# A change to a kernel

A Trainium2 kernel in raw Bass. Each change is traced through the code before it is run; then its result is given, and at the end why.

## The inputs

From the reference program:

~~~python
D_MODEL = 1024
BATCH = 1
SEQ = 512
DEPTH = 1
CHUNK = 64
HEAD_DIM = 64
N_HEADS_FOX = 8
N_HEADS_CHUNK = 8
WIDTH_FOX = N_HEADS_FOX * HEAD_DIM
WIDTH_CHUNK = N_HEADS_CHUNK * HEAD_DIM
LEFT_CHUNKS = 8
BAND_CHUNKS = LEFT_CHUNKS + 1
REL_CLIP = 128
Q_BLOCK = 128
D_FF = 2816
CONV_WIDTH = 3
LN_EPS = 1e-5
N_MOD = 6
PROJ_SIZES = (WIDTH_FOX, WIDTH_FOX, WIDTH_FOX, N_HEADS_FOX,
              WIDTH_CHUNK, WIDTH_CHUNK, WIDTH_CHUNK, D_MODEL, D_MODEL)
PROJ_COLS = sum(PROJ_SIZES)
DEPTH_2 = 2
N_MIXERS = 2
N_META = 16
N_HEADS = 16
QK_NOPE_DIM = 64
QK_ROPE_DIM = 32
QK_HEAD_DIM = QK_NOPE_DIM + QK_ROPE_DIM
V_HEAD_DIM = 64
Q_LORA_RANK = 384
KV_LORA_RANK = 256
ROPE_THETA = 10000.0
POOL_WINDOWS = (2, 4, 8, 16)
N_POOL_GROUPS = len(POOL_WINDOWS)
POOL_GROUP_DIM = D_MODEL // N_POOL_GROUPS
NORM_EPS = 1e-6
N_MLA_LAYERS = len(range(0, DEPTH_2, N_MIXERS))
N_POOL_LAYERS = DEPTH_2 - N_MLA_LAYERS
_drawn_inputs = setup_inputs
def setup_inputs(seed=0):
    out = dict(first_inputs(seed))
    for name, value in second_inputs(seed + 1).items():
        if name != "x":
            out[name + "_2"] = value
    return out
def setup_inputs(seed=0):
    import zlib
    import numpy as np
    out = dict(_drawn_inputs(seed))
    spreads = {}
    factors = {'rel_bias': 2.98, 'conv_b': 5.038, 'b_ada': 2.886, 'ffn_conv_b_2': 5.217}
    for name, (base, spread) in spreads.items():
        noise = np.random.default_rng([zlib.crc32(name.encode()), seed]).standard_normal(out[name].shape)
        drawn = base * np.exp(spread * noise) if base else spread * noise
        out[name] = __import__('jax').numpy.asarray(drawn.astype(out[name].dtype))
    for name, factor in factors.items():
        out[name] = (out[name] * factor).astype(out[name].dtype)
    return out
~~~

## The kernel

This version passes the check below. Parts that the changes do not touch are left out, as marked.

~~~python
from contextlib import ExitStack
import concourse.bass as bass
from concourse import mybir
P = 128
D = 1024
KD = D // P
S1 = 512
META = 16
S2 = S1 + META
H1 = 8
H2 = 16
FF = 2816
KF = FF // P
QB = 128
RQ, RKV = 384, 256
NOPE, ROPE = 64, 32
# ... lines 17 to 29 left out
ds = bass.ds
STAGES = [
# ... lines 32 to 43 left out
BATCH = {
# ... lines 45 to 52 left out
NB = {name: b for name, b, _ in STAGES}
FULL0, FREE0, _f, _u = {}, {}, 0, [0, 0, 0, 0]
def tiles_in(name, k, before=None):
# ... lines 56 to 61 left out
FREE_END = list(_u)
# ... lines 63 to 69 left out
ATT = {
# ... lines 71 to 90 left out
def program(nc, xT, meta, stream, ada, vecs, consts, rel, rope, yT):
    with ExitStack() as ctx:
        def sb(name, cols, dt=F32):
            return ctx.enter_context(nc.sbuf_tensor(name, [P, cols], dt))
        def region(*tensors):
            with ExitStack() as over:
                return [over.enter_context(nc.sbuf_tensor(n, [P, c], dt)) for n, c, dt in tensors]
        def sem(name):
            return ctx.enter_context(nc.semaphore(name))
# ... lines 100 to 104 left out
        work = sb("work", 4 * S2)
        RS = sb("RS", S2)
# ... lines 107 to 110 left out
        ones = sb("ones", P)
# ... lines 112 to 117 left out
        (m_out,) = region(("m_out", KD * S2, F32))
# ... lines 119 to 145 left out
        PS = ctx.enter_context(nc.psum_tensor("PS", [P, 4, 2 * 512], F32))
        w_in = [sem(f"w_in{i}") for i in range(RING)]
        w_hi_ok, w_lo_ok, w_used = sem("w_hi_ok"), sem("w_lo_ok"), sem("w_used")
        full = sem("full")
        free = [sem(f"free{i}") for i in range(4)]
        x_in, cst_in, set_up = sem("x_in"), sem("cst_in"), sem("set_up")
        ada_in = [sem(f"ada_in{i}") for i in range(4)]
        ada_used, ada_mm, cond_ok = sem("ada_used"), sem("ada_mm"), sem("cond_ok")
# ... lines 154 to 159 stand in the diff
        dve, act, pool = sem("dve_step"), sem("act_step"), sem("pool_step")
        f_z, f_e, f_ln, f_ok = sem("f_z"), sem("f_e"), sem("f_ln"), sem("f_ok")
        q_ok, v_ok = sem("q_ok"), sem("v_ok")
        tab_in, zero_ok, kr_ok, rope_hi = sem("tab_in"), sem("zero_ok"), sem("kr_ok"), sem("rope_hi")
        rope_lo = sem("rope_lo")
        stg_hi, stg_lo, rel_in, rel_ok = sem("stg_hi"), sem("stg_lo"), sem("rel_in"), sem("rel_ok")
        s_full, nmax_ok, p_ok, d_ok = sem("s_full"), sem("nmax_ok"), sem("p_ok"), sem("d_ok")
        pt_full, pt_hi, pt_lo, pv_done = sem("pt_full"), sem("pt_hi"), sem("pt_lo"), sem("pv_done")
        o_hi, o_lo = sem("o_hi"), sem("o_lo")
        g_ok, a_ok, m_ok, mh_ok, ml_ok = sem("g_ok"), sem("a_ok"), sem("m_ok"), sem("mh_ok"), sem("ml_ok")
        y_ok, c_ok, s_ok, mid_ok, midh_ok, midl_ok = (
            sem(s) for s in ("y_ok", "c_ok", "s_ok", "mid_ok", "midh_ok", "midl_ok"))
        out_done = sem("out_done")
        def x1(k):
            return X[:, k * S2 + META:(k + 1) * S2]
        def ht(t, k, n=S1):
            return t[:, k * S2:k * S2 + n]
        def v1(name, i):
            c = VEC[name]
            if isinstance(i, int):
                return vec[:, c + i:c + i + 1]
            return vec[:, ds(i + c, 1)]
# ... lines 182 to 188 left out
        def psum2(k):
            return PS[:, k, COL2:COL2 + S2]
        def psumT(k, T):
            return psum1(k) if T == S1 else psum2(k)
        def wait_tile(eng, name, bi, i, g=0):
            n, end, _ = BATCH[name][bi]
            if i == n - 1:
                eng.wait_ge(w_used, g * NB[name] + (BLK0[name] + end + 1 + RING))
            else:
                per = sum(x[0] - 1 for x in BATCH[name])
                own = sum(x[0] - 1 for x in BATCH[name][:bi])
                eng.wait_ge(full, g * per + (FULL0[name] + own + i + 1))
        def wait_out(eng, name, bi, i, g=0):
            eng.wait_ge(free[(BATCH[name][bi][2] + i) % 4], free_before(name, bi, i, g) + 2)
        def out_sem(name, bi, i):
            return free[(BATCH[name][bi][2] + i) % 4]
        class Chain:
            def __init__(self, eng, s):
                self.eng, self.s, self.base, self.k, self.g, self.per = eng, s, 0, 0, None, 0
            def done(self, ins):
                ins.then_inc(self.s, 1)
                self.k += 1
            def wait(self):
                n = self.base + self.k
                self.eng.wait_ge(self.s, n if self.g is None else self.g * self.per + n)
# ... lines 214 to 218 left out
        def over_pairs(eng, pairs, U, step, chain=None, per=0):
# ... lines 220 to 308 left out
        def _(pe):
            cnt_ = {"sq": 0, "norm": 0}
# ... lines 311 to 313 left out
            def spans(T):
                return [(0, S1, 0)] if T == S1 else [(0, HALF2, COL2), (HALF2, S2, COL2)]
            def mm3(out, w_h, w_l, x_h, x_l, cuts, start, stop):
                last = None
                for i, (w, x) in enumerate(((w_l, x_h), (w_h, x_l), (w_h, x_h))):
                    for a, b, c0 in cuts:
                        last = pe.matmul(out[:, c0 + a:c0 + b], w, x[:, a:b], start=start and i == 0,
# ... lines 321 to 324 left out
            def batch(name, bi, g, n, blocks, tiles, kks, cols, x, T, h_ready=None, w_tile=None):
                done = 0
                for bi_, b in enumerate(blocks):
# ... lines 328 to 330 left out
                    for m in range(tiles):
                        if bi_ == 0:
                            begin(name, bi, m, g)
                        for k in range(kk):
# ... lines 335 to 338 left out
                            last = mm3(PS[:, m, :], wtile(w_hi, slot, k, m, cols), wtile(w_lo, slot, k, m, cols),
# ... lines 340 to 345 left out
            def norm(n, T, ready, mean, src, four=0):
                if mean:
                    first = 3 if four else 0
                    for k in range(first, n):
                        if four and k == first:
                            pe.wait_ge(x4_ok, four)
                        elif ready is not None:
                            pe.wait_ge(ready[0], ready[1] + k + 1)
                        x = ht(m_out, 0) if four and k == first else src(k)
                        for a, b, c0 in spans(T):
                            last = pe.matmul(PS[:, 1, c0 + a:c0 + b], ones[:, :], x[:, a:b],
                                             start=k == first, stop=k == n - 1)
                    last.then_inc(n_mean, 1)
                if cnt_["norm"]:
                    pe.wait_ge(n_rs, cnt_["norm"])
                cnt_["norm"] += 1
                for k in range(n):
                    cnt_["sq"] += 1
                    pe.wait_ge(n_sq, cnt_["sq"])
                    for a, b, c0 in spans(T):
                        last = pe.matmul(PS[:, 0, c0 + a:c0 + b], ones[:, :], ht(work, k % (4 if mean else 2), T)[:, a:b],
                                         start=k == 0, stop=k == n - 1)
                    last.then_inc(n_sq_used, 1)
            def hx(T):
                return lambda k: (ht(H_hi, k, T), ht(H_lo, k, T))
            def attention(kind):
                tiles, keys, T, pairs, c0, u0, p0 = ATT[kind]
# ... lines 373 to 410 left out
                def turn_over(p, w):
# ... lines 412 to 416 left out
                    for j in range(i + 1):
                        k0, kn = keys[j]
                        o = 512 * (w % 2) + j * qn
                        last = pe.transpose(PS[0:kn, 2, o:o + qn], pb[0:qn, k0:k0 + kn], ident[0:qn, 0:qn])
                    last.then_inc(pt_full, 1)
                def outputs(p, par, late):
# ... lines 423 to 427 left out
                    for j in range(n):
# ... lines 429 to 437 left out
                        for n_, (l, r) in enumerate(((vl, sh), (vh, sl), (vh, sh))):
                            last = pe.matmul(
# ... lines 440 to 442 left out
                    last.then_inc(pv_done, 1)
# ... lines 444 to 471 left out
            def ada_turn(c):
                pe.wait_ge(ada_used, c * KD + (KD + 4))
                for m in range(KD):
                    last = pe.matmul(PS[:, 3, 512 + m:513 + m], ada_acc[:, m * P:(m + 1) * P], ones[:, 0:1],
                                     start=True, stop=True, skip_group_check=True)
                last.then_inc(ada_mm, 1)
# ... lines 478 to 483 left out
            with pe.Fori(0, 2) as g:
                for b in range(4):
                    slot = (BLK0["v"] + b) % RING
                    pe.wait_ge(w_lo_ok, g * 4 + (BLK0["v"] + b + 1 + RING))
                    for t in range(4):
                        if b == 0:
                            begin("v", 0, t, g)
                        for k in range(2):
# ... lines 492 to 494 left out
                            for j, (l, r) in enumerate(((H_lo, w_hi), (H_hi, w_lo), (H_hi, w_hi))):
                                last = pe.matmul(PS[:, t, 0:512], l[:, hs], r[:, wr],
                                                 start=kt == 0 and j == 0, stop=kt == 7 and j == 2)
                        if b == 3 and t < 3:
                            last.then_inc(full, 1)
                    last.then_inc(w_used, 1)
            for k in range(4):
                pe.wait_ge(free[k], FREE0["merge"][k] + 1)
# ... lines 503 to 521 left out
            def ffn(up, down, T, h0, mid0):
                with pe.Fori(0, 11) as g:
                    batch(up, 0, g, g * 4 + BLK0[up], range(4), 4, 2, 4, hx(T), T, h0)
                pe.wait_ge(midl_ok, mid0 + KF + 1)
                with pe.Fori(0, 2) as g:
                    batch(down, 0, g, g * 12 + BLK0[down], range(12), 4, DOWN_ROWS, 4,
                          lambda k: (ht(mid_hi, k, T), ht(mid_lo, k, T)), T)
            def norm_after(nxt, n, T, ready, mean, src, four=0):
# ... lines 530 to 535 stand in the diff
            norm_after("dqkv", KD, S1, (x_ok, 16), True, x1, 2)
            norm(KD, S2, None, False, None)
            batch("dqkv", 0, 0, BLK0["dqkv"], range(4), 4, 2, 4, hx(S2), S2, 16)
            batch("dqkv", 1, 0, BLK0["dqkv"], range(4, 6), 2, 4, 2, hx(S2), S2)
            norm_after("uq", 3, S2, None, False, None)
            norm(2, S2, None, False, None)
            pe.wait_ge(n_rs, cnt_["norm"])
            cx = lambda o: (lambda k: (ht(c_hi, o + k, S2), ht(c_lo, o + k, S2)))
            with pe.Fori(0, 2) as g:
                for b in range(4):
                    slot = (BLK0["uq"] + b) % RING
                    pe.wait_ge(w_lo_ok, g * 4 + (BLK0["uq"] + b + 1 + RING))
                    for j in range(2):
                        m = (2 * b + j) % 4
                        begin("uq", b, j, g)
                        for k in range(3):
                            pe.wait_ge(h_ok, 24 + k + 1)
                            xh, xl = cx(0)(k)
                            last = mm3(PS[:, m, :], wtile(w_hi, slot, k, j, 2), wtile(w_lo, slot, k, j, 2),
                                       xh, xl, spans(S2), k == 0, k == 2)
                        last.then_inc(full if j == 0 else w_used, 1)
            pe.wait_ge(h_ok, 29)
            for b in range(2):
                slot = (BLK0["uk"] + b) % RING
                pe.wait_ge(w_lo_ok, BLK0["uk"] + b + 1 + RING)
                for m in range(4):
                    begin("uk", b, m, 0)
                    for k in range(2):
                        xh, xl = cx(3)(k)
                        last = mm3(PS[:, m, :], wtile(w_hi, slot, k, m), wtile(w_lo, slot, k, m),
                                   xh, xl, spans(S2), k == 0, k == 1)
                    if m < 3:
                        last.then_inc(full, 1)
                last.then_inc(w_used, 1)
            for b in range(2):
                slot = (BLK0["uv"] + b) % RING
                pe.wait_ge(w_lo_ok, BLK0["uv"] + b + 1 + RING)
                for t in range(5):
                    begin("uv", b, t, 0)
                    t0 = KEYS2[t][0]
                    for k in range(2):
                        wr = slice(slot * BLK + k * 512, slot * BLK + k * 512 + 512)
                        cs = slice((3 + k) * S2 + t0, (3 + k) * S2 + t0 + P)
                        for j, (l, r) in enumerate(((c_lo, w_hi), (c_hi, w_lo), (c_hi, w_hi))):
                            last = pe.matmul(PS[:, t % 4, 0:512], l[:, cs], r[:, wr],
                                             start=k == 0 and j == 0, stop=k == 1 and j == 2)
                    if t < 4:
                        last.then_inc(full, 1)
                last.then_inc(w_used, 1)
            for k in range(4):
                pe.wait_ge(free[k], FREE0["wo"][k] + 1)
            attention("mla")["run"]()
            pe.wait_ge(o_lo, 16 + 1)
# ... lines 589 to 598 stand in the diff
                pe.wait_ge(w_lo_ok, BLK0["pool"] + b + 1 + RING)
                for m in range(4):
                    begin("pool", b, m, 0)
                    grp = m // 2
                    for k in range(2):
                        kt = (2 * b + grp) * 2 + k
                        pe.wait_ge(h_ok, 37 + kt + 1)
                        xh, xl = hx(S2)(kt)
                        last = mm3(PS[:, m, :], wtile(w_hi, slot, grp * 2 + k, m % 2, 2),
                                   wtile(w_lo, slot, grp * 2 + k, m % 2, 2), xh, xl, spans(S2), k == 0, k == 1)
# ... lines 609 to 620 stand in the diff
            def lower(n, slot):
                gp.wait_ge(w_hi_ok, n + 1)
                o = slice(slot * BLK, (slot + 1) * BLK)
                gp.tensor_tensor(w_lo[:, o], w_raw[:, o], w_hi[:, o].bitcast(F32), ALU.subtract)\
                  .then_inc(w_lo_ok, 1)
# ... lines 626 to 651 left out
            lower_blocks(BLK0["merge"] + RING, BLK0["wo"] + RING)
            gp.wait_ge(w_lo_ok, BLK0["wo"] + 2 * RING)
            for par, r in ((0, slice(64, 96)), (1, slice(32, 64))):
                gp.wait_ge(rope_hi, par + 1)
                gp.tensor_tensor(k2_lo[r, par * S2:(par + 1) * S2], kr[r, :],
                                 k2_hi[r, par * S2:(par + 1) * S2].bitcast(F32), ALU.subtract)\
                  .then_inc(rope_lo, 1)
            gp.wait_ge(rope_lo, 2)
            split_heads("mla")
# ... lines 661 to 667 stand in the diff
                act_.preload_act_table_set("natural_log_exp_and_others")
            def copy(out, in_, scale=1.0):
                return act_.activation(out, in_, ACT.Copy, scale=scale)
# ... lines 671 to 678 stand in the diff
                copy(w_hi[:, o], w_raw[:, o]).then_inc(w_hi_ok, 1)
            def stage(name, g=0, take=None):
                b = RING
                for bi, (_, end, _) in enumerate(BATCH[name]):
                    while b < end + RING:
                        upper(name, b, g)
                        b += 1
                    if take is not None:
                        take(bi)
                while b < NB[name] + RING:
                    upper(name, b, g)
                    b += 1
            def loop(name, turns, take=None, per=0):
                with act_.Fori(0, turns) as g:
                    chain.turn(g, per)
                    stage(name, g, None if take is None else lambda bi: take(g, bi))
                chain.end(turns)
            def norm(n, T, eps, src, ready, mean=False):
                if cnt_["t"]:
                    act_.wait_ge(h_ok, cnt_["t"])
                bufs = 4 if mean else 2
                for k in range(n):
                    if mean:
                        cnt_["xc"] += 1
                        act_.wait_ge(n_xc, cnt_["xc"])
                    else:
                        ready(k)
                    if k >= bufs:
# ... lines 707 to 712 stand in the diff
                                scale=1.0 / (n * P)).then_inc(n_ln, 1)
                act_.wait_ge(n_ln, cnt_["ln"])
                act_.activation(ht(work, 3, T), ht(work, 2, T), ACT.Exp, scale=-0.5).then_inc(n_r0, 1)
            def affine(gain, bias, n0):
# ... lines 717 to 722 stand in the diff
                    act_.wait_ge(t_ok, cnt_["t"])
                    copy(hi(k), ht(work, k % 2, T)).then_inc(t_hi, 1)
            def attention(kind):
                tiles, keys, T, pairs, c0, u0, p0 = ATT[kind]
# ... lines 727 to 730 left out
                def load_rel(p, par):
                    act_.dma_start(rel_raw[:, par * 256:(par + 1) * 256],
                                   rel[ds(p * 2 + par, 1)].rearrange("h p c -> p (h c)")).then_inc(rel_in, 16)
                def stage_head(p, par, j):
# ... lines 735 to 737 left out
                    if name == "v" and not (isinstance(p, int) and p0 + p + par == 0):
                        act_.wait_ge(pv_done, p * 4 + (4 * p0 + 2 * par))
                    copy(head_part(kind, name, par, 1), head_raw(kind, name, p, par)).then_inc(stg_hi, 1)
# ... lines 741 to 747 left out
                def weights(p, w):
# ... lines 749 to 758 left out
                    copy(dst[:, :].rearrange("p (j t) -> p j t", t=T)[:, 0:nj, q0:q0 + qn],
                         PS[:, 2, po:po + nj * qn].rearrange("p (j t) -> p j t", t=qn)).then_inc(pt_hi, 1)
                def take_out(p):
                    act_.wait_ge(pv_done, p * 4 + (4 * p0 + 6))
                    if mla:
                        copy(OK_hi[:, ds(p * S2 + SHIFT, S2)], PS[:, 3, 256:256 + S2]).then_inc(o_hi, 1)
                    else:
                        o = 8 if kind == "chunk" else 0
                        copy(O_split[:, ds(p * S1 + (o * S1 + SHIFT), S1)], PS[:, 3, 256:256 + S1]).then_inc(o_hi, 1)
                def stage(p, par, i):
                    if i < ns:
                        if kind == "chunk" and i == 0:
                            load_rel(p, par)
                        stage_head(p, par, i)
                def run(before=None, after=None):
                    def step(p, t, first, last):
# ... lines 775 to 782 left out
                        if par == 0:
                            stage(p, 1, i)
                        elif not last:
                            stage(p + 1, 0, i)
                        elif after is not None:
                            after["stage"](0, 0, i)
                        if t == 2 and not first:
                            take_out(p - 1)
                        elif t == 2 and before is not None:
                            before["last_out"]()
                    if before is None:
                        act_.wait_ge(pv_done, 4 * p0 + 2)
                        for i in range(ns):
                            stage(0, 0, i)
                    over_pairs(act_, pairs, U, step)
                    if after is None:
                        last_weights()
                        last_out()
                def last_weights():
                    weights(pairs - 1, U - 1)
# ... lines 803 to 809 stand in the diff
                        wait_tile(act_, up, 0, m, g)
                        c = layer * 8 * KF + 4 * m
                        act_.activation(ht(work, m, T), psumT(m, T), ACT.Identity,
                                        bias=v1("conv", g * 16 + (c + 3)), scale=v1("conv", g * 16 + (c + 2)))\
                            .then_inc(y_ok, 1)
                    for j in range(2):
                        wait_out(act_, up, 0, 2 * j, g)
                        act_.activation(ht(work, 2 * j, T), ht(work, 2 * j, T), ACT.Silu).then_inc(s_ok, 1)
                    for j in range(2):
                        act_.wait_ge(mid_ok, g * 2 + (mid0 + j + 1))
# ... lines 820 to 826 stand in the diff
            for b in range(RING):
                upper("forget", b)
            norm(KD, S1, 0, lambda k: ht(XC, k), None, True)
            split(KD, S1, lambda k: ht(H_hi, k))
            def take_forget(_):
                act_.wait_ge(f_z, 1)
                chain.done(act_.activation(work[0:8, 3 * S2:3 * S2 + S1], work[0:8, 3 * S2:3 * S2 + S1],
                                           ACT.Exp, scale=-1.0))
                chain.wait()
                act_.activation(work[0:8, 3 * S2:3 * S2 + S1], work[0:8, 3 * S2:3 * S2 + S1],
                                ACT.Ln, bias=1.0).then_inc(f_ln, 1)
            stage("forget", 0, take_forget)
            loop("qk", 4)
            loop("v", 2)
            act_.wait_ge(zero_ok, 4)
            for k in range(4):
                act_.wait_ge(free[k], FREE0["merge"][k] + 1)
# ... lines 844 to 846 left out
            def take_merge(g, bi):
                for m in range(4):
                    if bi in (0, 2):
# ... lines 850 to 854 left out
                        act_.activation(gate[:, m * S1:(m + 1) * S1], psum1(m), ACT.Sigmoid)\
                            .then_inc(out_sem("merge", bi, m), 1)
                    if bi == 3:
                        act_.wait_ge(a_ok, g * 4 + (4 + m + 1))
                        copy(mg_hi[:, ds((g * 4 + m) * S1, S1)], acc[:, m * S1:(m + 1) * S1]).then_inc(mh_ok, 1)
            loop("merge", 2, take_merge)
            log_and_exp()
            loop("out", 2)
            norm(KD, S1, 0, x1, None, True)
# ... lines 864 to 870 stand in the diff
            act_.dma_start(cos_t[:, :], rope[0]).then_inc(tab_in, 16)
            act_.dma_start(sin_t[:, :], rope[1]).then_inc(tab_in, 16)
            act_.wait_ge(x_in, 32)
            x2 = lambda k: ht(X, k, S2)
# ... lines 875 to 877 left out
            stage("dqkv")
# ... lines 879 to 883 left out
            def take_uq(g, bi):
                for j in range(2):
                    m = BATCH["uq"][bi][2] + j
                    wait_tile(act_, "uq", bi, j, g)
                    act_.activation(Q2[:, ds((g * 8 + (2 * bi + j)) * S2, S2)], psum2(m), ACT.Copy,
                                    scale=(NOPE + ROPE) ** -0.5).then_inc(q_ok, 1)
            loop("uq", 2, take_uq)
            def take_uk(bi):
                for m in range(4):
                    wait_tile(act_, "uk", bi, m)
                    copy(ht(K2, 4 * bi + m, S2), psum2(m)).then_inc(out_sem("uk", bi, m), 1)
            stage("uk", 0, take_uk)
            stage("uv")
            for k in range(4):
                act_.wait_ge(free[k], FREE0["wo"][k] + 1)
            act_.wait_ge(zero_ok, 8)
            act_.wait_ge(kr_ok, 2)
            for par, r in ((0, slice(64, 96)), (1, slice(32, 64))):
# ... lines 902 to 935 stand in the diff
            chain = Chain(v, dve)
            for k in range(4):
                v.sem_inc(free[k], 1)
            v.sem_inc(ada_used, 4)
# ... lines 940 to 944 left out
            def loop(turns, per, body):
                with v.Fori(0, turns) as g:
                    chain.turn(g, per)
                    body(g)
                chain.end(turns)
            def less_mean(n, T, src, xc):
                cnt_["mean"] += 1
                v.wait_ge(n_mean, cnt_["mean"])
                for k in range(n):
                    v.scalar_tensor_tensor(xc(k), psumT(1, T), -1.0 / (n * P), src(k), ALU.mult, ALU.add)\
                        .then_inc(n_xc, 1)
            def norm(n, T, eps, src=None, xc=None):
                if xc is not None:
                    less_mean(n, T, src, xc)
                cnt_["r0"] += 1
                a, b, r0 = ht(work, 0, T), ht(work, 1, T), ht(work, 3, T)
                rs = RS[:, 0:T]
                v.wait_ge(n_ln, cnt_["r0"])
                chain.done(v.tensor_scalar(b, psumT(0, T), 1.0 / (n * P), eps, ALU.mult, ALU.add))
                v.wait_ge(n_r0, cnt_["r0"])
                chain.done(v.scalar_tensor_tensor(a, r0, -0.5, r0, ALU.mult, ALU.mult))
                chain.wait()
                chain.done(v.tensor_tensor(a, a, b, ALU.mult))
                chain.wait()
                v.scalar_tensor_tensor(rs, a, 1.5, r0, ALU.add, ALU.mult).then_inc(n_rs, 1)
                v.wait_ge(n_rs, cnt_["r0"])
            def split(n, T, make, hi, lo):
                for k in range(n + 1):
                    if k < n:
                        if k >= 2:
                            v.wait_ge(h_ok, cnt_["hi"])
                        make(k, ht(work, k % 2, T)).then_inc(t_ok, 1)
                    if k:
                        cnt_["hi"] += 1
                        v.wait_ge(t_hi, cnt_["hi"])
                        v.tensor_tensor(lo(k - 1), ht(work, (k - 1) % 2, T), hi(k - 1).bitcast(F32), ALU.subtract)\
                            .then_inc(h_ok, 1)
            v.memset(ones[:, :], 1.0).then_inc(set_up, 1)
            v.memset(F_bf[:, :], 0.0).then_inc(set_up, 1)
            v.wait_ge(cst_in, 48)
            for t, src in ((ident_bf, ident[:, :]), (causal_bf, work[:, 0:P]), (chunk_bf, work[:, P:2 * P]),
                           (ident_r, ident[:, :])):
                v.tensor_copy(t[:, :], src).then_inc(set_up, 1)
# ... lines 988 to 991 left out
            def ada_part(c, g=None, k0=0, k1=KD):
                for k in range(k0, k1):
# ... lines 994 to 999 left out
                    else:
                        v.wait_ge(ada_used, off(n + 4, 8))
                        ins = v.scalar_tensor_tensor(ada_acc[:, :], w, cond[:, k:k + 1], ada_acc[:, :],
                                                     ALU.mult, ALU.add)
                    ins.then_inc(ada_used, 1)
            def ada_out(c, part):
# ... lines 1006 to 1013 left out
                chain.wait()
# ... lines 1015 to 1024 left out
            def modulated(src, scale, shift):
                def make(k, out):
                    chain.done(v.tensor_tensor(out, src(k), RS[:, 0:S1], ALU.mult))
                    chain.wait()
# ... lines 1029 to 1031 left out
            chain.wait()
# ... lines 1033 to 1036 left out
            v.tensor_scalar(fa, PS[0:8, 0, 0:S1], vec[0:8, VEC["b_f"]:VEC["b_f"] + 1], None, ALU.add)\
                .then_inc(free[0], 1)
# ... lines 1039 to 1078 left out
            def attention(kind):
                tiles, keys, T, pairs, c0, u0, p0 = ATT[kind]
# ... lines 1081 to 1168 left out
            def take_merge(g):
                v.wait_ge(ml_ok, g * 4 + 4)
                for bi in (1, 3):
                    for m in range(4):
# ... lines 1173 to 1175 left out
                        v.tensor_tensor(am if bi == 1 else gm, psum1(m), gm, ALU.mult)\
                            .then_inc(out_sem("merge", bi, m), 1)
                        if bi == 3:
                            wait_out(v, "merge", 3, m, g)
                            v.tensor_tensor(am, am, gm, ALU.add).then_inc(a_ok, 1)
                for m in range(4):
                    v.wait_ge(mh_ok, g * 4 + (m + 1))
                    o = (g * 4 + m) * S1
                    v.tensor_tensor(mg_lo[:, ds(o, S1)], acc[:, m * S1:(m + 1) * S1],
                                    mg_hi[:, ds(o, S1)].bitcast(F32), ALU.subtract).then_inc(ml_ok, 1)
            loop(2, 0, take_merge)
            def residual(name, part, x0):
                def body(g):
                    for m in range(4):
                        wait_tile(v, name, 0, m, g)
                        w = ht(work, m, S1)
                        v.tensor_scalar(w, psum1(m), modp[:, g * 4 + (part * 8 + m):g * 4 + (part * 8 + m) + 1], None, ALU.mult)\
                            .then_inc(free[m], 1)
                        wait_out(v, name, 0, m, g)
                        x = x1(g * 4 + m)
                        v.scalar_tensor_tensor(x, x, ALPHA, w, ALU.mult, ALU.add).then_inc(x_ok, 1)
# ... lines 1197 to 1201 left out
                chain.wait()
                v.tensor_tensor(s0, s0, s1, ALU.add).then_inc(x4_ok, 1)
                body(1)
            def scaled_x():
                for k in range(KD):
                    v.tensor_tensor(x1(k), x1(k), RS[:, 0:S1], ALU.mult).then_inc(xr_ok, 1)
            def ffn(up, T, layer, y0, mid0):
                def body(g):
                    for j in range(2):
                        for tap in range(2):
                            for m in (2 * j, 2 * j + 1):
                                if tap == 0:
                                    v.wait_ge(y_ok, g * 4 + (y0 + m + 1))
                                elif m == 2 * j:
                                    chain.wait()
                                y, u = ht(work, m, T), psumT(m, T)
                                s = 1 + tap
                                w = v1("conv", g * 16 + (layer * 8 * KF + 4 * m + 1 - tap))
                                ins = v.scalar_tensor_tensor(y[:, s:], u[:, :T - s], w, y[:, s:], ALU.mult, ALU.add)
                                chain.done(ins) if tap == 0 else ins.then_inc(free[m], 1)
                    for j in range(2):
                        v.wait_ge(s_ok, g * 2 + (mid0 + j + 1))
                        wait_out(v, up, 0, 2 * j + 1, g)
                        y = ht(work, 2 * j + 1, T)
                        v.tensor_tensor(y, ht(work, 2 * j, T), y, ALU.mult).then_inc(mid_ok, 1)
                    for j in range(2):
                        v.wait_ge(midh_ok, g * 2 + (mid0 + j + 1))
                        o = (g * 2 + j) * S2
                        v.tensor_tensor(mid_lo[:, ds(o, T)], ht(work, 2 * j + 1, T),
                                        mid_hi[:, ds(o, T)].bitcast(F32), ALU.subtract).then_inc(midl_ok, 1)
                loop(11, 4, body)
# ... lines 1233 to 1237 left out
            ffn("up_a", S1, 0, 0, 0)
            residual("down_a", 5, 16)
            norm(KD, S1, LN_EPS, x1, x1)
            scaled_x()
            x2 = lambda k: ht(X, k, S2)
            h2, l2 = (lambda k: ht(H_hi, k, S2)), (lambda k: ht(H_lo, k, S2))
# ... lines 1244 to 1249 stand in the diff
                    if k >= 2:
                        v.wait_ge(x_ok, x0 + k - 1)
                    chain.done(v.scalar_tensor_tensor(w, ht(m_out, k, S2), v1(gain, i0 + k), RS[:, :],
                                                      ALU.mult, ALU.mult))
                    chain.wait()
                    v.tensor_tensor(x2(k), x2(k), w, ALU.add).then_inc(x_ok, 1)
# ... lines 1256 to 1259 left out
            for bi, m, dst in [(0, i, ht(Q2, i, S2)) for i in range(4)] + [(1, 0, ht(Q2, 4, S2)), (1, 1, kr[:, :])]:
                wait_tile(v, "dqkv", bi, m)
                v.tensor_copy(dst, psum2(m)).then_inc(out_sem("dqkv", bi, m), 1)
# ... lines 1263 to 1265 left out
            for r in (slice(32, 64), slice(64, 96)):
                w = ht(K2, 0, S2)[r, :]
                chain.done(v.stream_shuffle(w, kr[r, :], swap))
                chain.wait()
                chain.done(v.tensor_tensor(w, w, sin_t[r, :], ALU.mult))
                chain.done(v.tensor_tensor(kr[r, :], kr[r, :], cos_t[r, :], ALU.mult))
                chain.wait()
                v.tensor_tensor(kr[r, :], kr[r, :], w, ALU.add).then_inc(kr_ok, 1)
# ... lines 1274 to 1281 left out
            def take_uq(g):
                s = (NOPE + ROPE) ** -0.5
                for bi in range(4):
                    for j in range(2):
# ... lines 1286 to 1288 left out
                        w = ht(work, j, S2)[r, :]
                        chain.wait()
                        v.wait_ge(q_ok, g * 8 + (2 * bi + j + 1))
                        chain.done(v.scalar_tensor_tensor(q, PS[r, m, COL2:COL2 + S2], s, cos_t[r, :], ALU.mult,
                                                          ALU.mult))
                        v.stream_shuffle(w, PS[r, m, COL2:COL2 + S2], swap).then_inc(out_sem("uq", bi, j), 1)
                        wait_out(v, "uq", bi, j, g)
                        chain.done(v.scalar_tensor_tensor(w, w, s, sin_t[r, :], ALU.mult, ALU.mult))
                        chain.wait()
                        chain.done(v.tensor_tensor(q, q, w, ALU.add))
            v.wait_ge(h_ok, cnt_["hi"])
            loop(2, 24, take_uq)
            chain.wait()
            for bi in range(2):
                for t in range(5):
                    wait_tile(v, "uv", bi, t)
                    o = t * D + bi * 512
                    v.tensor_copy(v_raw2[:, o:o + 512], PS[:, t % 4, 0:512]).then_inc(out_sem("uv", bi, t), 1)
# ... lines 1307 to 1317 stand in the diff
            def pooled(k, out):
                w = POOLS[k // 2]
                a = ht(pool_a, k % 2, S2)
                chain.done(v.scalar_tensor_tensor(a, x2(k), v1("mix_pre", KD + k), RS[:, :], ALU.mult, ALU.mult))
                s, step = a, 1
                bufs = [ht(pool_s, 0, S2), ht(pool_s, 1, S2)]
                while step < w:
                    chain.wait()
                    n = bufs.pop(0)
                    chain.done(v.tensor_copy(n[:, 0:step], s[:, 0:step]))
                    chain.done(v.tensor_tensor(n[:, step:], s[:, step:], s[:, :S2 - step], ALU.add))
                    if s is not a:
# ... lines 1330 to 1332 left out
                chain.wait()
                i = VEC["cnt"] + 16 * (k // 2)
                small_ = pool_c[:, 0:16]
                chain.done(v.tensor_tensor(small_, s[:, 0:16], vec[:, i:i + 16], ALU.mult))
                chain.done(v.scalar_tensor_tensor(out[:, 16:], s[:, 16:], 1.0 / w, a[:, 16:], ALU.mult,
                                                  ALU.subtract))
# ... lines 1339 to 1349 stand in the diff
    return a.reshape(-1, P, a.shape[-1])
def columns(a):
    return a.reshape(-1, P).T
def weight_stream(np, w):
# ... lines 1354 to 1359 left out
    def cut(m, c0, width, kk=2):
        m = rows(m[:, c0:c0 + width])
# ... lines 1362 to 1374 left out
    def ffn(up, down):
        a, b = (up[:, i * FF:(i + 1) * FF].reshape(D, KF, P) for i in range(2))
        both = np.stack([a, b], 2).reshape(D, 2 * FF)
        for g in range(11):
            cut(both, 512 * g, 512)
        for g in range(2):
            m, k = rows(down[:, 512 * g:512 * (g + 1)]), 0
            for n in DOWN_ROWS:
                put(m[k:k + n])
                k += n
# ... lines 1385 to 1419 left out
    for name, src in (("mix_pre", "norm_mix_pre_2"), ("mix_post", "norm_mix_post_2"),
                      ("ffn_pre", "norm_ffn_pre_2"), ("ffn_post", "norm_ffn_post_2"),
                      ("q_norm", "mla_q_norm_2"), ("kv_norm", "mla_kv_norm_2"), ("pool_scale", "pool_scale_2")):
# ... lines 1423 to 1465 left out
~~~

## The check

Each version is built for the chip and then run in the instruction-level simulator with its race detector on. The run must end, and the outputs must be finite and agree with the reference within bounds. A version can fail by a data race, a semaphore race, a deadlock, NaN or inf, wrong values, a read of memory that it has not written, or a refusal by the build. The simulator fills memory that was never written with NaN and refuses most reads of bytes that still belong to an earlier tile.

## Change 1, to the kernel above

~~~diff
--- before.py
+++ after.py
@@ -154,6 +154,7 @@
         n_mean, n_xc, n_sq, n_sq_used, n_ln, n_r0, n_rs = (
             sem(s) for s in ("n_mean", "n_xc", "n_sq", "n_sq_used", "n_ln", "n_r0", "n_rs"))
         t_ok, t_hi, h_ok = sem("t_ok"), sem("t_hi"), sem("h_ok")
+        sq4_ok, sum4_ok = sem("sq4_ok"), sem("sum4_ok")
         x4_ok = sem("x4_ok")
         xr_ok = sem("xr_ok")
         x_ok = sem("x_ok")
@@ -530,6 +531,21 @@
                 for k in (0, 1):
                     pe.wait_ge(free[k], FREE0[nxt][k] + 1)
                 norm(n, T, ready, mean, src, four)
+            def norm_four(nxt, n4):
+                pe.wait_ge(free[0], (FREE0[nxt] if nxt else FREE_END)[0] + 1)
+                pe.wait_ge(n_rs, cnt_["norm"])
+                cnt_["norm"] += 1
+                for m in range(-1, 4):
+                    if m < 0:
+                        pe.wait_ge(sum4_ok, n4)
+                    else:
+                        cnt_["sq"] += 1
+                        pe.wait_ge(n_sq, cnt_["sq"])
+                    src = RS[:, :] if m < 0 else ht(work, m, S2)
+                    for a, b, c0 in spans(S2):
+                        last = pe.matmul(PS[:, 0, c0 + a:c0 + b], ones[:, :], src[:, a:b], start=m < 0, stop=m == 3)
+                    if m >= 0:
+                        last.then_inc(n_sq_used, 1)
             norm_after("up_a", KD, S1, (x_ok, 0), True, x1, 1)
             norm_after("up_a", KD, S1, (x_ok, 8), True, x1)
             ffn("up_a", "down_a", S1, 8, 0)
@@ -589,10 +605,10 @@
             with pe.Fori(0, 2) as g:
                 batch("wo", 0, g, g * 4 + BLK0["wo"], range(4), 4, 2, 4,
                       lambda k: (OK_hi[:, SHIFT + k * S2:SHIFT + (k + 1) * S2], ht(OQ_lo, 2 * k, S2)), S2)
-            norm_after("up_b", KD, S2, None, False, None)
+            norm_four("up_b", 1)
             norm(KD, S2, None, False, None)
             ffn("up_b", "down_b", S2, 29, KF)
-            norm_after("pool", KD, S2, None, False, None)
+            norm_four("pool", 2)
             norm(KD, S2, None, False, None)
             for b in range(2):
                 slot = (BLK0["pool"] + b) % RING
@@ -609,12 +625,10 @@
                     if m < 3:
                         last.then_inc(full, 1)
                 last.then_inc(w_used, 1)
-            norm_after("up_c", KD, S2, None, False, None)
+            norm_four("up_c", 3)
             norm(KD, S2, None, False, None)
             ffn("up_c", "down_c", S2, 45, 2 * KF)
-            for k in (0, 1):
-                pe.wait_ge(free[k], FREE_END[k] + 1)
-            norm(KD, S2, None, False, None)
+            norm_four(None, 4)
         @block.gpsimd
         def _(gp):
             gp.sem_inc(w_lo_ok, RING)
@@ -661,7 +675,7 @@
             lower_blocks(BLK0["wo"] + RING, NBLK)
         @block.scalar
         def _(act_):
-            cnt_ = {"sq": 0, "xc": 0, "ln": 0, "t": 0}
+            cnt_ = {"sq": 0, "xc": 0, "ln": 0, "t": 0, "four": 0}
             chain = Chain(act_, act)
             act_.sem_inc(p_ok, 2)
             def log_and_exp():
@@ -671,8 +685,7 @@
             def upper(name, b, g=0):
                 n = BLK0[name] + b
                 slot = n % RING
-                per = NB[name] if not isinstance(g, int) else 0
-                g = g if per else 0
+                per = NB[name]
                 act_.wait_ge(w_in[slot], g * (16 * per // RING) + 16 * (n // RING + 1))
                 act_.wait_ge(w_used, g * per + (n + 1))
                 o = slice(slot * BLK, (slot + 1) * BLK)
@@ -707,6 +720,8 @@
                         act_.wait_ge(n_sq_used, cnt_["sq"] + 1 - bufs)
                     act_.activation(ht(work, k % bufs, T), src(k), ACT.Square).then_inc(n_sq, 1)
                     cnt_["sq"] += 1
+                deviation(n, T, eps)
+            def deviation(n, T, eps):
                 act_.wait_ge(n_sq_used, cnt_["sq"])
                 cnt_["ln"] += 1
                 act_.activation(ht(work, 2, T), psumT(0, T), ACT.Ln, bias=v1("eps", eps),
@@ -717,6 +732,24 @@
                 for k in range(KD):
                     act_.wait_ge(xr_ok, n0 + k + 1)
                     act_.activation(x1(k), x1(k), ACT.Identity, bias=v1(bias, k), scale=v1(gain, k)).then_inc(x_ok, 1)
+            def take_squared(name, scale=None):
+                cnt_["four"] += 1
+                def take(g, bi):
+                    half = bi if name == "pool" else g
+                    for m in range(4):
+                        wait_tile(act_, name, bi, m | 1 if name == "pool" else m, g)
+                        tile = ht(m_out, 4 * half + m, S2)
+                        copy(tile, psum2(m), 1.0 if scale is None else v1(scale, 4 * half + m))\
+                            .then_inc(out_sem(name, bi, m), 1)
+                        wait_out(act_, name, bi, m, g)
+                        if not half and m == 0:
+                            act_.wait_ge(h_ok, cnt_["t"])
+                        if half and m == 0:
+                            act_.wait_ge(sum4_ok, cnt_["four"])
+                        act_.activation(ht(work, m, S2), tile, ACT.Square).then_inc(n_sq if half else sq4_ok, 1)
+                cnt_["sq"] += 4
+                for g in range(1 if name == "pool" else 2):
+                    stage(name, g, lambda bi: take(g, bi))
             def split(n, T, hi):
                 for k in range(n):
                     cnt_["t"] += 1
@@ -803,7 +836,7 @@
                 def last_out():
                     take_out(pairs - 1)
                 return {"run": run, "stage": stage, "last_weights": last_weights, "last_out": last_out}
-            def ffn(up, down, T, layer, mid0, y0, down_take=None, down_per=0):
+            def ffn(up, down, T, layer, mid0):
                 def take(g, _):
                     act_.wait_ge(midl_ok, g * 2 + (mid0 + 1))
                     for m in range(4):
@@ -820,7 +853,10 @@
                         copy(mid_hi[:, ds((g * 2 + j) * S2, T)], ht(work, 2 * j + 1, T)).then_inc(midh_ok, 1)
                 loop(up, 11, take)
                 log_and_exp()
-                loop(down, 2, down_take, down_per)
+                if T == S1:
+                    loop(down, 2)
+                else:
+                    take_squared(down)
             act_.wait_ge(cst_in, 48)
             act_.activation(cond[:, :], v1w("c", 8), ACT.Silu).then_inc(cond_ok, 1)
             log_and_exp()
@@ -864,7 +900,7 @@
             affine("ln1_g", "ln1_b", 0)
             norm(KD, S1, 0, lambda k: ht(XC, k), None, True)
             split(KD, S1, lambda k: ht(H_hi, k))
-            ffn("up_a", "down_a", S1, 0, 0, 0)
+            ffn("up_a", "down_a", S1, 0, 0)
             norm(KD, S1, 0, x1, None, True)
             affine("ln2_g", "ln2_b", KD)
             act_.wait_ge(w_used, BLK0["dqkv"] + RING)
@@ -902,34 +938,20 @@
                 copy(k2_hi[r, par * S2:(par + 1) * S2], kr[r, :]).then_inc(rope_hi, 1)
             act_.wait_ge(zero_ok, 10)
             attention("mla")["run"]()
-            def take_m(name):
-                def take(g, bi):
-                    for m in range(4):
-                        wait_tile(act_, name, bi, m, g)
-                        copy(m_out[:, ds((g * 4 + m) * S2, S2)], psum2(m)).then_inc(out_sem(name, bi, m), 1)
-                return take
-            def m_ready(name):
-                return lambda k: wait_out(act_, name, 0, k % 4, k // 4)
-            mt = lambda k: ht(m_out, k, S2)
-            loop("wo", 2, take_m("wo"))
-            norm(KD, S2, 1, mt, m_ready("wo"))
+            take_squared("wo")
+            deviation(KD, S2, 1)
             norm(KD, S2, 1, x2, x_new(32))
             split(KD, S2, lambda k: ht(H_hi, k, S2))
-            ffn("up_b", "down_b", S2, 1, KF, 44, take_m("down_b"))
-            norm(KD, S2, 1, mt, m_ready("down_b"))
+            ffn("up_b", "down_b", S2, 1, KF)
+            deviation(KD, S2, 1)
             norm(KD, S2, 1, x2, x_new(40))
             split(KD, S2, lambda k: ht(H_hi, k, S2))
-            def take_pool(bi):
-                for m in range(4):
-                    wait_tile(act_, "pool", bi, m | 1)
-                    act_.activation(ht(m_out, 4 * bi + m, S2), psum2(m), ACT.Copy,
-                                    scale=v1("pool_scale", 4 * bi + m)).then_inc(out_sem("pool", bi, m), 1)
-            stage("pool", 0, take_pool)
-            norm(KD, S2, 1, mt, lambda k: wait_out(act_, "pool", k // 4, k % 4))
+            take_squared("pool", "pool_scale")
+            deviation(KD, S2, 1)
             norm(KD, S2, 1, x2, x_new(48))
             split(KD, S2, lambda k: ht(H_hi, k, S2))
-            ffn("up_c", "down_c", S2, 2, 2 * KF, 88, take_m("down_c"))
-            norm(KD, S2, 1, mt, m_ready("down_c"))
+            ffn("up_c", "down_c", S2, 2, 2 * KF)
+            deviation(KD, S2, 1)
         @block.vector
         def _(v):
             cnt_ = {"r0": 0, "mean": 0, "hi": 0}
@@ -1244,6 +1266,13 @@
             def scaled(src, gain, i0):
                 return lambda k, out: v.scalar_tensor_tensor(out, src(k), v1(gain, i0 + k), RS[:, :],
                                                              ALU.mult, ALU.mult)
+            def add_four(n4):
+                v.wait_ge(sq4_ok, 4 * n4)
+                chain.done(v.tensor_tensor(RS[:, :], ht(work, 0, S2), ht(work, 1, S2), ALU.add))
+                w = ht(work, 2, S2)
+                chain.done(v.tensor_tensor(w, w, ht(work, 3, S2), ALU.add))
+                chain.wait()
+                v.tensor_tensor(RS[:, :], RS[:, :], w, ALU.add).then_inc(sum4_ok, 1)
             def post(gain, i0, x0):
                 for k in range(KD):
                     w = ht(work, 2 + k % 2, S2)
@@ -1307,11 +1336,13 @@
             for t in (k2_hi, k2_lo, v2_hi, v2_lo):
                 v.memset(t[:, :].bitcast(F32), 0.0).then_inc(zero_ok, 1)
             attention("mla")["run"]()
+            add_four(1)
             norm(KD, S2, RMS_EPS)
             post("mix_post", 0, 32)
             norm(KD, S2, RMS_EPS)
             split(KD, S2, scaled(x2, "ffn_pre", 0), h2, l2)
             ffn("up_b", S2, 1, 44, KF)
+            add_four(2)
             norm(KD, S2, RMS_EPS)
             post("ffn_post", 0, 40)
             norm(KD, S2, RMS_EPS)
@@ -1339,11 +1370,13 @@
                 chain.wait()
                 return v.tensor_tensor(out[:, 0:16], small_, a[:, 0:16], ALU.subtract)
             split(KD, S2, pooled, h2, l2)
+            add_four(3)
             norm(KD, S2, RMS_EPS)
             post("mix_post", KD, 48)
             norm(KD, S2, RMS_EPS)
             split(KD, S2, scaled(x2, "ffn_pre", KD), h2, l2)
             ffn("up_c", S2, 2, 88, 2 * KF)
+            add_four(4)
             norm(KD, S2, RMS_EPS)
             post("ffn_post", KD, 56)
 def rows(a):
~~~

### Trace

**Step 1. Hunks in order.**
- Semaphores: `sq4_ok` and `sum4_ok` are added.
- PE: `norm_four` is added. It uses `PS[:, 0]`, `RS`, `work` 0..3, `free[0]`, `n_rs`, `sum4_ok`, `n_sq` and `n_sq_used`. It replaces four norms: after wo, down_b, pool and down_c.
- ACT `cnt_` gains `"four"`. `upper` uses `per = NB[name]` for an integer `g` too.
- ACT `norm` is cut, and its tail becomes `deviation`.
- ACT `take_squared` is added. It touches `m_out`, `work` 0..3, `free[m]`, `sq4_ok`, `n_sq`, `sum4_ok` and `h_ok`.
- ACT `ffn` loses three parameters, and its callers change.
- `take_m`, `m_ready` and `take_pool` go.
- DVE: `add_four` is added before four norms. It reads `work` 0..3 and writes `RS` and `work` 2.

**Step 2. `upper` with integer g.** The old code forced the stride to 0 when `g` was an integer. Now `stage(name, 1, ...)` gives `w_used >= 1 * per + n + 1` and `w_in[slot] >= 16 * per // RING + 16 * (n // RING + 1)`. These are the expressions that the former register loop evaluated at g=1. They are exact when RING divides `NB[name]`, and the old loop with its fixed `slot` needed that too. At g=0 (forget, dqkv, uk, uv, pool) the stride multiplies zero. `stage` passes `g` into every `upper`, so no integer 1 reaches it except from `take_squared`. The counts stand.

**Step 3. Waits in the unrolled takes.** `wait_tile(act_, name, bi, ..., g)` at g=1, m=3 asks `w_used >= NB + BLK0 + end + 1 + RING`; at m=0..2 it asks `full >= per + FULL0 + ... + m + 1`. Both are integers now and equal the loop's old values. For pool, `g` is 0, `bi` is 0 or 1, and `m | 1` gives 1,1,3,3 as in the deleted `take_pool`. The removed lambdas already called `wait_out(..., 0, k % 4, k // 4)` with an integer `g`, so `free_before`, whose body is left out, takes that form. The deleted `loop` ran `chain.turn` with a stride of 0 and no chain step, so no count on `act` is lost.

**Step 4. First half, writes into `work`.** Does anything still use `work` when the first squares land?
- ACT copies tile 0 into `m_out`, waits for its own copy by `wait_out`, then `act_.wait_ge(h_ok, cnt_["t"])`, then writes Square into `work` 0. Tiles 1..3 follow in the same queue, behind the same wait.
- down_b and down_c: the last users of `work` are the FFN's `mid_lo` subtractions, which increment `midl_ok`. PE runs `pe.wait_ge(midl_ok, mid0 + KF + 1)` before any down matmul, and ACT's `wait_tile` follows those matmuls. `work` 2j is read by the product that raises `mid_ok`, which precedes `midh_ok` and `midl_ok`. All four tiles are free.
- pool: PE can finish batch 0 with only four of the eight H tiles made, while DVE still makes others in `work` 0 and 1. The full `h_ok` wait closes exactly that gap. `work` 3, read by DVE as `r0`, was finished before `n_rs`, which DVE waited on before the split.
- wo: PE waits `o_lo >= 17` first, so attention's outputs are complete. DVE's `take_uq` steps in `work` end in `chain.wait()`. The body of DVE's attention is left out, so any use of `work` there rests on the outputs that PE awaited.

**Step 5. `add_four` and the second half.** ACT posts 4 increments of `sq4_ok` per call, so 4, 8, 12, 16 against `4 * n4` for n4=1..4, in the same order wo, down_b, pool, down_c. DVE makes RS = w0 + w1 and w2 = w2 + w3, then `chain.wait()`, then RS = RS + w2 with `sum4_ok`. The two sums have finished before the third reads them. The Trainium skill's Vector page says a same-engine read after write needs a semaphore, and this chain has it.

May ACT overwrite `work` 0 too early? At half=1, m=0 it runs `act_.wait_ge(sum4_ok, cnt_["four"])`, and `cnt_["four"]` was raised to n4 on entry. The last add's completion implies that the earlier reads ended. So `work` 0..3 are all free.

**Step 6. Older readers of RS.** DVE overwrites RS at `add_four`. After norms with `scaled`, each make reading RS posts `t_ok`, ACT answers `t_hi`, and DVE waits for it. In `pooled` the RS read is a chained step, followed by waits. PE's read of RS in `norm_four` comes after `sum4_ok`; the next RS write is in DVE's `norm` after `n_ln`, and that follows ACT's `n_sq_used >= cnt_["sq"]`. The last `n_sq_used` belongs to a later matmul, and matmuls complete in program order by the skill's TensorE page. That read is covered.

**Step 7. Square counts.** ACT adds 4 to `cnt_["sq"]` per call and posts `n_sq` four times, only in the second half. PE adds 1 for m=0..3 and waits, then posts `n_sq_used` four times. The pair stays equal before the next `norm`. That norm's k=0,1 have no `n_sq_used` wait, but `deviation` already awaited all. `deviation` also waits before writing `work` 2 and 3, and DVE writes `work` 1 and 0 only after `n_ln` and `n_r0`. DVE's `norm` needs one `n_ln`, one `n_r0` and posts one `n_rs`; PE raises `cnt_["norm"]` once. All in step.

**Step 8. PSUM in `norm_four`.** PE waits `free[0] >= FREE0[nxt][0] + 1`, the count after both halves' copies out of slot 0, or `FREE_END[0] + 1` at the end. Dropping `free[1]` matters only if slot 1 is written. The output is `PS[:, 0, ...]`, and the following non-mean `norm` writes slot 0 as well. Slots are 1024 floats, two banks each, so ACT copying slots 1..3 touches other banks. The preceding norm's DVE read of slot 0 closes with `pe.wait_ge(n_rs, cnt_["norm"])`.

Accumulation: m=-1 starts each of the two spans, m=0..3 continue, m=3 stops. The cuts at 264 with `COL2` are those the old norm used, with a start on each cut. The sum has four tiles through RS and four direct, eight in all, scaled by `1 / (n * P)` with n=8. The value is right.

**Step 9. Cycle.** PE waits for ACT's second half, ACT waits there for DVE's `sum4_ok`, DVE waits for ACT's first half. The first half needs PE's first tiles and `h_ok`, both earlier. Is DVE held before `add_four`? Its FFN loop ends without any down tile, and the pool split needs only `t_hi` from ACT's preceding `split`. PE's second-half batch needs `free` from the first half and weights. ACT's g=1 `upper` calls that come before its g=1 take wait only on blocks loaded and used. No cycle.

**Step 10. Legality and names.** RS and `work` are F32 SBUF, as the old square operands were. The Copy with a per-partition scale existed in `take_pool`. `y0` does not appear in the shown body of ACT's `ffn`, and the callers pass five arguments. `take_squared` and `deviation` are defined before `ffn` runs. `down_a` with T=S1 keeps `loop(down, 2)`, and its DVE residual is untouched. Square, Copy, Ln and Exp run after `log_and_exp` or after attention. Two more semaphores stay within the 256 on the core, of which some are reserved, by the listed names.

**Step 11. `m_out` reuse.** Copies land at the same tiles as before. Square reads each after `wait_out`, and DVE's `post` reads after `n_ln`, which follows all copies. `m_out` shares its region with other tensors through `region`, but the copy times are governed by the same waits as before.

**Step 12. Weighing.** No fault was found. The riskiest new access is ACT's Square into `work` 0 and 1 during pool's first batch, with DVE's split still running; `act_.wait_ge(h_ok, cnt_["t"])` closes it. The second is the overwrite in the second half, closed by the `sum4_ok` wait. The remaining doubt lies in left-out attention lines that may touch `work` or `RS`. The forecast is a pass.

Verdict before the run: it passes the check (chance of passing: 88 in 100).

### Result

The version passed the check.

## Why change 1 passed

A near version failed with a data race:

~~~text
RaceCondition: Single-core race (core 0)
WRITE(work) without proper synchronization with prior op READ(work) which is DVE instruction #1475, but this WRITE is only synchronized with DVE instructions through #1474.
Prior Instruction I-10463 : DVE TensorTensor wait:S[t_hi]>=44 out=[dt.float32r@H_lo_set+3168:[[4224, 128], [1, 528]]] in=[dt.float32@work_set:[[2112, 128], [1, 528]], dt.float32@H_hi_set+3168:[[4224, 128], [1, 528]]] op=AluOpType.subtract  update:S[h_ok]++1
Current Instruction I-7919 : ACT Activation wait:S[free0]>=59 out=[dt.float32@work_set:[[2112, 128], [1, 528]]] in=[dt.float32@m_out_set:[[4224, 128], [1, 528]], 0, 1, 0] func=ActivationFunctionType.Square  update:S[sq4_ok]++1
~~~

From that version to this one:

~~~diff
--- before.py
+++ after.py
@@ -743,4 +743,6 @@
                             .then_inc(out_sem(name, bi, m), 1)
                         wait_out(act_, name, bi, m, g)
+                        if not half and m == 0:
+                            act_.wait_ge(h_ok, cnt_["t"])
                         if half and m == 0:
                             act_.wait_ge(sum4_ok, cnt_["four"])
~~~

The change moves ACT's `Square` into `work` 0..3 right behind each copy out of PSUM, while DVE may still be in the preceding `split`. The pool stage is the exposed place. PE waits per tile with `pe.wait_ge(h_ok, 37 + kt + 1)`, so the first pool batch needs only part of H, and ACT can copy and square its tiles while DVE still runs `v.tensor_tensor(lo(k - 1), ht(work, (k - 1) % 2, T), ...)` on `work` 0 or 1.

The line that holds this is `act_.wait_ge(h_ok, cnt_["t"])` under `if not half and m == 0:`. `h_ok` is raised by that subtraction itself, so the full count means every such read has completed.

The near version lacks exactly these two lines. Its message names DVE's `TensorTensor` subtract from `work`, updating `h_ok`, as the read, and ACT's `Square` into `work`, updating `sq4_ok`, as the unordered write. The write waited only for `free0`, its own copy. The `sq4_ok` update places it in a first half. The subtract waits for `t_hi` 44, which is 37 + 7, and writes H at 3168 = 6 * 528, so it belongs to tile 6 of pool's split, whose counts start at 37. The rule comes from the code and the message: a semaphore raised by ACT's own copy says nothing of DVE's later reads.

On a chip. No chip run of this version is shown, and a pass in the simulator leaves that open.

The trace in hindsight. The forecast was right. Step 4 decided it: it named DVE still making tiles "in `work` 0 and 1" during pool's first batch and closed it with the full `h_ok` wait, the line whose absence raced. Step 5's overwrite in the second half is closed by `sum4_ok`; its removal was not run.

Step 4's "PE can finish batch 0 with only four of the eight H tiles made" holds on recount: `kt = (2 * b + grp) * 2 + k` gives 0..3 for b=0, and the wait `37 + kt + 1` reaches 41, so four tiles is the right number for the matmuls. 

Step 4's wo case and step 3's `free_before` rested on left-out lines; the pass settles them for the simulator only.

To carry over. When a consumer is moved earlier so that it writes a scratch buffer while another engine's preceding pass may still be reading it, check that its wait covers that pass's last read, not just the writer's own input; per-tile waits upstream are what let the two overlap.
